# A change to a kernel

A Trainium2 kernel in Tile for eight cores. Each change is traced through the code before it is run; then its result is given, and at the end why.

## The inputs

From the reference program:

~~~python
D_MODEL = 1024
BATCH = 1
SEQ = 512
DEPTH = 2
RET_HEAD_DIM = 128
RET_WIDTH = D_MODEL // 2
RET_HEADS = RET_WIDTH // RET_HEAD_DIM
HGRN_HEAD_DIM = 128
HGRN_WIDTH = D_MODEL - RET_WIDTH
HGRN_HEADS = HGRN_WIDTH // HGRN_HEAD_DIM
MIX_WIDTH = RET_WIDTH + HGRN_WIDTH
IN_WIDTHS = [RET_WIDTH] * 4 + [HGRN_WIDTH] * 5
IN_COLS = sum(IN_WIDTHS)
RET_CHUNK = 128
HGRN_CHUNK = 64
ROPE_BASE = 10000.0
N_EXPERTS = 16
CAPACITY_FACTOR = 2
EXPERT_FF = 1024
NORM_EPS = 1e-6
kernel_name = "hymba_style_retention_hgrn2_expert_choice_encoder"
_drawn_inputs = setup_float32
def setup_float32(seed: int = 0) -> dict:
    key = jax.random.key(0)
    ks = jax.random.split(key, 14)
    f32 = jnp.float32
    x = jax.random.normal(ks[0], (BATCH, SEQ, D_MODEL), f32)
    norm1_g = 1.0 + 0.02 * jax.random.normal(ks[1], (DEPTH, D_MODEL), f32)
    w_in = jax.random.normal(ks[2], (DEPTH, D_MODEL, IN_COLS), f32) * D_MODEL ** -0.5
    ret_norm_g = 1.0 + 0.02 * jax.random.normal(ks[3], (DEPTH, RET_WIDTH), f32)
    hgrn_norm_g = 1.0 + 0.02 * jax.random.normal(ks[4], (DEPTH, HGRN_WIDTH), f32)
    w_out = jax.random.normal(ks[5], (DEPTH, MIX_WIDTH, D_MODEL), f32) * MIX_WIDTH ** -0.5
    lower_bounds = 0.1 * jax.random.normal(ks[6], (DEPTH, HGRN_WIDTH), f32)
    norm2_g = 1.0 + 0.02 * jax.random.normal(ks[7], (DEPTH, D_MODEL), f32)
    w_router = jax.random.normal(ks[8], (DEPTH, D_MODEL, N_EXPERTS), f32) * D_MODEL ** -0.5
    w_gate = jax.random.normal(ks[9], (DEPTH, N_EXPERTS, D_MODEL, EXPERT_FF), f32) * D_MODEL ** -0.5
    w_up = jax.random.normal(ks[10], (DEPTH, N_EXPERTS, D_MODEL, EXPERT_FF), f32) * D_MODEL ** -0.5
    w_down = jax.random.normal(ks[11], (DEPTH, N_EXPERTS, EXPERT_FF, D_MODEL), f32) * EXPERT_FF ** -0.5
    final_norm_g = 1.0 + 0.02 * jax.random.normal(ks[12], (D_MODEL,), f32)
    return {"x": x, "norm1_g": norm1_g, "w_in": w_in, "ret_norm_g": ret_norm_g,
            "hgrn_norm_g": hgrn_norm_g, "w_out": w_out, "lower_bounds": lower_bounds,
            "norm2_g": norm2_g, "w_router": w_router, "w_gate": w_gate, "w_up": w_up,
            "w_down": w_down, "final_norm_g": final_norm_g}
def setup_float32(seed=0):
    import zlib
    import numpy as np
    out = dict(_drawn_inputs(seed))
    spreads = {}
    factors = {'ret_norm_g': 8.966,
     'hgrn_norm_g': 8.664,
     'lower_bounds': 7.022,
     'final_norm_g': 8.324,
     'norm2_g': 4.857}
    for name, (base, spread) in spreads.items():
        noise = np.random.default_rng([zlib.crc32(name.encode()), seed]).standard_normal(out[name].shape)
        drawn = base * np.exp(spread * noise) if base else spread * noise
        out[name] = __import__('jax').numpy.asarray(drawn.astype(out[name].dtype))
    for name, factor in factors.items():
        out[name] = (out[name] * factor).astype(out[name].dtype)
    return out
def setup_inputs():
    return {k: jnp.asarray(v).astype(jnp.bfloat16) for k, v in setup_float32(0).items()}
~~~

## The kernel

This version passes the check below. Parts that the changes do not touch are left out, as marked.

~~~python
import math
import numpy as np
import ml_dtypes
from contextlib import ExitStack
from concourse import mybir
import concourse.bass as bass
BF = mybir.dt.bfloat16
F16 = mybir.dt.float16
F32 = mybir.dt.float32
AF = mybir.ActivationFunctionType
OP = mybir.AluOpType
AX = mybir.AxisListType
SYNC = mybir.DependencyInfo(mybir.DependencyClass.Sync, mybir.DependencyReason.DATA)
G8 = [list(range(8))]
# ... lines 15 to 22 left out
def core_tables():
# ... lines 24 to 26 left out
    for c in range(8):
# ... lines 28 to 30 left out
        D = D.reshape(2, 128, 256).transpose(1, 0, 2).reshape(128, 512)
        edge = np.exp(lg * (a if h else 256 - a))
        ang = (256 * h + a)[None, :] * inv[:, None]
# ... lines 34 to 40 stand in the diff
            for part in range(3):
                r = 16 * part + 2 * c + e
                sel[r, e * 128:(e + 1) * 128] = 1.0
                sel[r, 256 + e * 64:256 + (e + 1) * 64] = 1.0
                sel[r, 384 + e] = 1.0
        f.append(np.concatenate([cos, sin, hc, np.broadcast_to(edge, (128, 256)), D], 1))
        b.append(sel)
# ... lines 48 to 58 left out
def kernel(tc, ins, outs):
    nc = tc.nc
    V, A, P, T, S = nc.vector, nc.scalar, nc.gpsimd, nc.tensor, nc.sync
    pid = nc.partition_id()
    head = pid // 2
    hf = pid % 2
    ctf, ctb = core_tables()
    stf, stb = shared_tables()
    ccf_d = nc.inline_tensor(ctf, name="core_f")
# ... lines 68 to 70 left out
    def gate(dma, after):
        if after is not None:
            tc.add_manual_dep(dma.ins, after.ins.name, SYNC, reason="dma slot")
        return dma
    with tc.sbuf_pool(name="sb", bufs=1) as sb, tc.psum_pool(name="ps", bufs=8) as pp, ExitStack() as stack:
        mp = stack.enter_context(tc.sbuf_pool(name="mix0", bufs=1))
        def ps(name="ps"):
            return pp.tile([128, 512], F32, name=name, tag="ps")
        def load_tables_set(after=None):
# ... lines 80 to 88 left out
        A.dma_start(out=cb[:], in_=cb_d[:, :])
        for t in range(2):
            S.dma_start(out=xin[:, t, :], in_=ins["x"][0, bass.ds(256 * hf + 128 * t, 128), :])
        A.dma_start(out=g8[:], in_=ins["norm1_g"][0].rearrange("(k p) -> k p", p=128))
        idB, onesB, NL = cb[:, 0:128], cb[:, 128:192], cb[:, 192:320]
        WIN_ORDER = (5, 6, 4, 1, 2, 7, 0, 8, 3)
        def load_win(l, after=None, mid=None):
            w = sb.tile([128, 8, 9, 128], BF, name="win", tag="W")
            src = ins["w_in"][l].rearrange("(k p) c -> p k c", p=128)
            for j, g in enumerate(WIN_ORDER):
                o = head * 128 + g * 512
                if j == 4 and mid is not None:
                    mid()
                gate(S.dma_start(out=w[:, :, j, :], in_=src[:, :, bass.ds(o, 128)]), after)
            return w
# ... lines 104 to 110 left out
        def load_half(l, n, pool, bufs, after):
            u, e, f = KEYS[n]
            t = pool.tile([128, 8, 512], BF, name="wexp", tag="wexp", bufs=bufs)
            gate(S.dma_start(out=t[:], in_=ins[NMS[u]][l, e].rearrange("(k p) c -> p k c", p=128)[:, :, f * 512:(f + 1) * 512]), after)
            wexp[l][KEYS[n]] = t
        ccf = sb.tile([128, 1286], F32, name="ccf")
        win = load_win(0, mid=lambda: S.dma_start(out=ccf[:], in_=ccf_d[bass.ds(pid, 1), :, :].rearrange("o p f -> p (o f)")))
        cs = sb.tile([128, 643], F32, name="cs")
        S.dma_start(out=cs[:], in_=cs_d[:, :])
# ... lines 120 to 126 stand in the diff
        pairM = cs[:, 0:128]
        iota64, inv128, epsc = cs[:, 128:129], cs[:, 129:130], cs[:, 130:131]
        mA = cs[:, 131:387].rearrange("p (d t) -> p d t", d=2)
        mL = cs[:, 387:643].rearrange("p (d t) -> p d t", d=2)
        selB = [ccb[:, e * 128:(e + 1) * 128] for e in range(2)]
# ... lines 132 to 144 stand in the diff
                S.dma_start(out=t[c * 64:(c + 1) * 64, :], in_=src[c * 512:(c + 1) * 512].partition_broadcast(64))
            return t
        wr = []
        g2 = []
        for l in range(2):
            w = sb.tile([128, 8, 16], BF, name=f"wr{l}")
            S.dma_start(out=w[:], in_=ins["w_router"][l].rearrange("(k p) c -> p k c", p=128))
            wr.append(w)
            g2.append(gain(ins["norm2_g"][l], f"g2_{l}"))
        g1 = gain(ins["norm1_g"][1], "g1_1")
# ... lines 155 to 160 stand in the diff
        junk = sb.tile([128, 512], F32, name="junk")
        colf = sb.tile([128, 6], F32, name="colf")
        idF = sb.tile([128, 128], F32, name="idF")
        idH = sb.tile([128, 128], F16, name="idH")
        lb1 = sb.tile([128, 2], F32, name="lb1")
        def rstd_of(acc_ap, n, nparts=128):
            r = sb.tile([128, 1], F32, name="rstd", tag="rstd", bufs=3)
            A.activation(r[:], acc_ap, AF.Ln, scale=1.0 / n, bias=epsc)
            A.activation(r[:], r[:], AF.Exp, scale=-0.5)
            return r
        def norm(gb, pool):
            ss = sb.tile([128, 1], F32, name="ss", tag="ss", bufs=2)
            A.activation(junk[:], h[:], AF.Square, accum_out=ss[:])
            q = ps()
            T.matmul(q[:, 0:1], pairM, ss[:], start=True, stop=True)
            r = rstd_of(q[:, 0:1], 1024)
# ... lines 177 to 183 stand in the diff
                else:
                    V.tensor_tensor(hl[:, 1, :], xf[:], hl[:, 0, :], OP.subtract)
# ... lines 186 to 203 stand in the diff
            QK = mp.tile([128, 3, 2, 2, 256], F32, name="QK")
            P.memset(QK[:], 0.0)
            xa = mp.tile([128, 2, 8, 256], BF, name="xa", tag="xa")
            if l == 0:
                r4 = sb.tile([128, 2], F32, name="r4")
                gcol = sb.tile([128, 8], F32, name="gcol")
                epsc0 = sb.tile([128, 1], F32, name="epsc0")
                rowR = mp.tile([128, 256], F32, name="rowR")
                dg = mp.tile([128, 2, 128], F32, name="dg", tag="q128")
# ... lines 213 to 216 left out
                for t in range(2):
# ... lines 218 to 222 left out
                    xg32 = mp.tile([128, 8, 128], F32, name="xg32", tag=("exs", "post")[t])
                    for kh in range(2):
                        ks = slice(4 * kh, 4 * kh + 4)
                        hi = xa[:, 0, ks, t * 128:(t + 1) * 128]
                        V.tensor_tensor(xg32[:, ks, :], q[:, ks, :], gcol[:, ks].unsqueeze(2).to_broadcast([128, 4, 128]), OP.mult)
                        A.activation(hi, xg32[:, ks, :], AF.Copy)
                        (V if kh == 0 else P).tensor_tensor(xa[:, 1, ks, t * 128:(t + 1) * 128], xg32[:, ks, :], hi, OP.subtract)
                A.activation(r4[:], r4[:], AF.Ln, scale=1.0 / 1024, bias=epsc0)
                A.activation(r4[:], r4[:], AF.Exp, scale=-0.5)
                for t in range(2):
# ... lines 233 to 254 stand in the diff
                lbf = colf[:, 4:6]
                V.tensor_tensor(lbm[:], lbf[:, 0:1], lbf[:, 1:2], OP.max)
                V.tensor_scalar(lbf, lbf, lbm[:], None, OP.subtract)
                A.activation(lbf, lbf, AF.Exp)
                V.tensor_tensor(lbm[:], lbf[:, 0:1], lbf[:, 1:2], OP.add)
# ... lines 260 to 262 left out
            if l == 0:
                V.tensor_copy(idH[:], idB)
            def proj(ps_ap, g, t0, t1):
# ... lines 266 to 272 stand in the diff
            proj(zFB[:, 256:512], 1, 0, 256)
            if l == 0:
                rps = ps("rps")
                for t in range(2):
                    T.matmul(rps[:, t * 128:(t + 1) * 128], onesF[:, 0:128], dg[:, t, :], start=True, stop=True)
                A.activation(rowR[:], rps[:, 0:256], AF.Copy)
                rope_tab = mp.tile([128, 2, 256], F32, name="ropet", tag="xL0")
                cosr, sinr = rope_tab[:, 0, :], rope_tab[:, 1, :]
                P.tensor_tensor(cosr, cosT, rowR[:], OP.mult)
# ... lines 282 to 294 left out
            zz = mp.tile([128, 4, 768], F32, name="zz", tag="big")
            z, ez, sg = zz[:, 0, :], zz[:, 1, :], zz[:, 2, :]
            lf = zz[:, 3, 0:512]
            kk = zz[:, 0, 0:512]
            q2 = mp.tile([128, 256], F32, name="q2", tag="q2")
# ... lines 300 to 309 left out
            else:
                A.activation(sg[:, fl], sg[:, fl], AF.Exp, scale=-1.0)
                V.tensor_scalar(lf, sg[:, fl], lb1[:, 1:2], lb1[:, 0:1], OP.mult, OP.add)
                A.activation(lf, lf, AF.Ln)
                V.scalar_tensor_tensor(kk, sg[:, fl], lb1[:, 1:2], ez[:, fl], OP.mult, OP.mult)
            pf = mp.tile([128, 2, 257], F32, name="pf", tag="pf")
            V.memset(pf[:, :, 0:1], 0.0)
            for d in range(2):
                V.tensor_tensor_scan(pf[:, d, 1:257], onesF[:], lf[:, d * 256:(d + 1) * 256], 0.0, OP.mult, OP.add)
            pflat = pf[:].rearrange("p d t -> p (d t)")
            tv = pflat[:, 1:513].rearrange("p (d t) -> p d t", d=2)
# ... lines 321 to 340 stand in the diff
                V.tensor_tensor(t2[64:128, :], src[0:64, :], sinr[0:64, :], OP.mult)
                V.tensor_tensor(dst, src, cosr, OP.mult)
                P.tensor_tensor(dst, dst, t2[:], OP.add)
            kT = mp.tile([128, 256], F32, name="kT", tag="kT")
            rope(kT[:], zqk[:, 256:512])
            vt = []
            for s in range(2):
                vp = ps("vp")
# ... lines 349 to 362 left out
            sst, sall = exs[:, 2, :], exs[:, 3:11, :]
# ... lines 364 to 366 left out
            for s in range(2):
                T.transpose(kxp[:, s * 128:(s + 1) * 128], kT[:, s * 128:(s + 1) * 128], idF[:])
                T.transpose(kxp[:, 256 + s * 128:384 + s * 128], kE[:, s * 128:(s + 1) * 128], idF[:])
            for s in range(2):
                A.activation(kx[:, s * 128:(s + 1) * 128], kxp[:, s * 128:(s + 1) * 128], AF.Copy, scale=wcol[:, s:s + 1])
            V.tensor_copy(kx[:, 256:512], kxp[:, 256:512])
            gp = ps("gp")
            proj(gp[:, 0:256], 7, 0, 256)
            stp = ps("stp")
            for y in range(2):
                for s in range(2):
# ... lines 378 to 386 stand in the diff
                            tv.rearrange("p d (b u) -> p d b u", u=16),
                            pf[:, 0:2, 8:257:16].unsqueeze(3).to_broadcast([128, 2, 16, 16]), OP.subtract)
            V.tensor_scalar(x2f, x2f, -42.0, 42.0, OP.max, OP.min)
            ep = mp.tile([128, 2, 256], F32, name="ep", tag="ep")
            em = mp.tile([128, 2, 256], F32, name="em", tag="em")
            A.activation(ep[:], xA[:], AF.Exp)
            A.activation(em[:], xA[:], AF.Exp, scale=-1.0)
            P.tensor_tensor(ep[:, 0, :], ep[:, 0, :], q2[:], OP.mult)
            V.tensor_tensor(em[:, 0, :], em[:, 0, :], k2[:, 0, :], OP.mult)
# ... lines 396 to 398 left out
            for b in range(2):
                sl = slice(b * 128, (b + 1) * 128)
                T.matmul(bA[:, b * 128:(b + 1) * 128], em[:, 0, sl], ep[:, 0, sl], start=True, stop=True)
                T.matmul(bA[:, 256 + b * 128:256 + (b + 1) * 128], ep[:, 1, sl], em[:, 1, sl], start=True, stop=True)
            bB = ps("bB")
            bC = ps("bC")
            for li, L in enumerate((16, 32, 64, 128)):
                ns = 128 // L
                tvL = tv.rearrange("p d (s z u) -> p d s z u", z=2, u=L)
# ... lines 408 to 416 stand in the diff
                    q128 = mp.tile([128, 2, 2, 256], F32, name="q128", tag="q128")
                    qt, kt = q128[:, 0, :, :], q128[:, 1, :, :]
                qv = qt.rearrange("p d (s z u) -> p d s z u", z=2, u=L)
                kv = kt.rearrange("p d (s z u) -> p d s z u", z=2, u=L)
                qs = q2[:].rearrange("p (s z u) -> p s z u", z=2, u=L)
                ks = k2.rearrange("p d (s z u) -> p d s z u", z=2, u=L)
                for d in range(2):
                    zq, zk = 1 - d, d
                    P.tensor_tensor(qv[:, d, :, zq, :], xv[:, d, :, zq, :], qs[:, :, zq, :], OP.mult)
                    V.tensor_tensor(kv[:, d, :, zk, :], xv[:, d, :, zk, :], ks[:, d, :, zk, :], OP.mult)
                if li < 3:
                    for b in range(2):
                        sl = slice(b * 128, (b + 1) * 128)
                        if li < 2:
                            dst = bB[:, li * 256 + b * 128:li * 256 + (b + 1) * 128]
                        else:
                            dst = bC[:, b * 384:b * 384 + 128]
# ... lines 434 to 440 left out
            qW = mp.tile([128, 256], F32, name="qW", tag="qW")
            P.tensor_tensor(xE[:, 0, :], xE[:, 0, :], q2[:], OP.mult)
            P.tensor_tensor(qW[:], qT[:], wrow, OP.mult)
            post = mp.tile([128, 3072], F32, name="post", tag="post")
            sh = post[:, 0:512].rearrange("p (s t) -> p s t", s=2)
            sr = post[:, 512:1024].rearrange("p (s t) -> p s t", s=2)
            m1 = post[:, 1024:1536].rearrange("p (d b t) -> p d b t", d=2, b=2)
            m2 = post[:, 1536:2048].rearrange("p (d b t) -> p d b t", d=2, b=2)
# ... lines 449 to 456 stand in the diff
            V.tensor_tensor(sr, rp[:].rearrange("p (s t) -> p s t", s=2), Dret, OP.mult)
            V.tensor_tensor(m1, bA[:].rearrange("p (d b t) -> p d b t", d=2, b=2),
                            mA.unsqueeze(2).to_broadcast([128, 2, 2, 128]), OP.mult)
            V.tensor_tensor(m2, bB[:].rearrange("p (d b t) -> p d b t", d=2, b=2),
                            mL.unsqueeze(2).to_broadcast([128, 2, 2, 128]), OP.mult)
            P.tensor_tensor(m2[:, 0], m2[:, 0], m2[:, 1], OP.add)
            V.tensor_tensor(m1[:, 0], m1[:, 0], m1[:, 1], OP.add)
            for b in range(2):
                A.activation(sh[:, b, (1 - b) * 128:(2 - b) * 128], bC[:, 128 + b * 128:256 + b * 128], AF.Copy)
                V.tensor_tensor(m1[:, 0, b, :], m1[:, 0, b, :], bC[:, b * 384:b * 384 + 128], OP.add)
                V.tensor_tensor(sh[:, b, b * 128:(b + 1) * 128], m1[:, 0, b, :], m2[:, 0, b, :], OP.add)
            gz = mp.tile([128, 512], F32, name="gz", tag="gz")
            ge = mp.tile([128, 512], F32, name="ge", tag="ge")
            gn = normed(gp[:], 2, "gn", "xA")
            V.tensor_scalar(gz[:], gn, -80.0, None, OP.max)
            A.activation(ge[:], gz[:], AF.Exp, scale=-1.0)
            A.activation(ge[:], ge[:], AF.Ln, bias=1.0)
# ... lines 474 to 481 stand in the diff
            T.matmul(ro[:, 0:256], so[:, 0:128], qW[:], start=False, stop=True)
            A.activation(sq[:, 0:256], ro[:, 0:256], AF.Square)
            ho = ps("ho")
            T.matmul(ho[:, 0:256], so[:, 128:256], xE[:, 0, :], start=True, stop=False)
            for s in range(2):
                T.matmul(ho[:, 0:256], vt[s][:, 128:256], sh[:, s, :], start=False, stop=(s == 1))
            msq = ps("msq")
            T.matmul(msq[:, 0:256], onesF[:, 0:128], sq[:, 0:256], start=True, stop=True)
            A.activation(sq[:, 256:512], ho[:, 0:256], AF.Square)
            msh = ps("msh")
            T.matmul(msh[:, 0:256], onesF[:, 0:128], sq[:, 256:512], start=True, stop=True)
            rr = mp.tile([128, 256], F32, name="rr", tag="em")
            A.activation(rr[:], msq[:, 0:256], AF.Ln, scale=1.0 / 128, bias=epsc)
            A.activation(rr[:], rr[:], AF.Exp, scale=-0.5)
# ... lines 496 to 547 stand in the diff
                xf = norm(g2[l], mo)
# ... lines 549 to 556 stand in the diff
                    for k in range(8):
                        T.matmul(lg[0:64, 0:16], xT2[:, a, k, :], wr[l][:, k, :], start=(n == 0), stop=(n == 15))
                        n += 1
                af = mo.tile([64, 16], F32, name="af", tag="af")
                a3 = mo.tile([64, 3, 16], BF, name="a3", tag="a3")
                am = mo.tile([64, 2], F32, name="am", tag="am")
                V.reduce_max(am[:, 0:1], lg[0:64, 0:16], AX.X, negate=True)
                A.activation(af[:], lg[0:64, 0:16], AF.Exp, bias=am[:, 0:1], accum_out=am[:, 1:2])
# ... lines 565 to 567 left out
                V.tensor_tensor(af[:], af[:], a3[:, 0, :], OP.subtract)
                V.tensor_copy(a3[:, 1, :], af[:])
                V.tensor_tensor(a3[:, 2, :], af[:], a3[:, 1, :], OP.subtract)
                afp = pp.tile([48, 64], BF, name="afp", tag="ps")
                T.transpose(afp[:], a3[:].rearrange("p a e -> p (a e)"), idB[0:64, 0:64])
# ... lines 573 to 583 stand in the diff
                    T.matmul(cp[:, 2 * j:2 * j + 2], aN[:, 128 * j:128 * j + 128], sel2, start=True, stop=True)
                ac = mo.tile([128, 8], F32, name="ac", tag="ac")
                V.tensor_copy(ac[:], cp[:, 0:8])
                arp, arS = [], []
                for e in range(2):
                    ar = ps("ar")
                    T.matmul(ar[:], selB[e], aR, start=True, stop=True)
                    a_s = mo.tile([128, 512], F32, name="arS", tag="arS", bufs=2)
                    A.activation(a_s[:], ar[:], AF.Copy)
                    arp.append(ar)
                    arS.append(a_s)
                aes = ps("aes")
                T.matmul(aes[:], selS, aR, start=True, stop=True)
                rk = ps("rk")
                for e in range(2):
                    for j in range(4):
                        cm = mo.tile([128, 512], BF, name="cm", tag="cm", bufs=3)
# ... lines 601 to 624 stand in the diff
                A.activation(Pm[:, 0:4, :], pd[:, 0:4, :], AF.Copy)
                V.tensor_copy(Pm[:, 4:8, :], pd[:, 4:8, :])
                gt = mo.tile([128, 1], F32, name="gt", tag="gt")
                xe = mo.tile([128, 8, 128], F16, name="xe", tag="xe")
                for j in range(4):
                    gx = [ps("gx0"), ps("gx1")]
                    for r in range(8):
                        for c in range(2):
                            T.matmul(gx[c][:, 0:128], xg[c * 64:(c + 1) * 64, r, j * 128:(j + 1) * 128],
                                     Pm[c * 64:(c + 1) * 64, r, :], start=(r == 0), stop=(r == 7))
                    A.activation(xe[:, j, :], gx[0][:, 0:128], AF.Copy)
                    V.tensor_copy(xe[:, 4 + j, :], gx[1][:, 0:128])
# ... lines 637 to 645 stand in the diff
                                         wexp[l][u, e, f][:, k, :], start=(k == 0), stop=(k == 7))
                    s_ = A.activation(junk[:], gu[0][:], AF.Silu)
                    V.tensor_tensor(hid[:, f * 512:(f + 1) * 512], junk[:], gu[1][:], OP.mult)
                    return s_
                def turn(f):
                    hp = pp.tile([128, 4, 128], F16, name="hp", tag="ps")
                    for k in range(4):
                        T.transpose(hp[:, k, :], hid[:, (4 * f + k) * 128:(4 * f + k + 1) * 128], idH[:])
                    V.tensor_copy(hT[:, 4 * f:4 * f + 4, :], hp[:])
                yp = [ps("yp0"), ps("yp1")]
                def down(f, k0):
                    for k in range(k0, k0 + 4):
                        for e in range(2):
# ... lines 659 to 666 stand in the diff
                down(0, 4)
                down(1, 4)
                load_tables_set(silu)
                ydt = F16
                na = 1
                yh = mo.tile([128, na, 1024], F16, name="yh", tag="yh")
                ys = [mo.tile([128, 8, 256], ydt, name="ys", tag=tg) for tg in ("xg", "ys")]
                yr = mo.tile([128, 2, 8, 256], ydt, name="yr", tag="yr")
                for f in range(2):
                    sl = slice(f * 512, (f + 1) * 512)
                    if f == 0:
# ... lines 678 to 717 stand in the diff
~~~

## The check

Each version is built for the chip and then run in the instruction-level simulator with its race detector on. The run must end, and the outputs must be finite and agree with the reference within bounds. A version can fail by a data race, a semaphore race, a deadlock, NaN or inf, wrong values, a read of memory that it has not written, or a refusal by the build. The simulator fills memory that was never written with NaN and refuses most reads of bytes that still belong to an earlier tile. Tile gives a tile its slot at its first write; tiles of one tag take their slots in the order in which the code first writes them, while other ready work may be reordered; a deadlock over slots is found when the kernel is built.

## Change 1, to the kernel above

~~~diff
--- before.py
+++ after.py
@@ -34,7 +34,7 @@
         cos = np.concatenate([np.cos(ang), np.cos(ang)], 0)
         sin = np.concatenate([np.sin(ang), -np.sin(ang)], 0)
         hc = np.zeros((128, 6))
-        hc[:, 0], hc[:, 1], hc[:, 2] = h, 1 - h, -(1 - h)
+        hc[:, 0], hc[:, 1], hc[:, 2] = h, 1 - h, 2 * h - 1
         hc[:, 4:6] = edge.reshape(2, 128).T * 128.0 ** -0.5
         sel = np.zeros((128, 386))
         for e in range(2):
@@ -120,7 +120,7 @@
         ccb = sb.tile([48, 386], BF, name="ccb")
         S.dma_start(out=ccb[:], in_=ccb_d[bass.ds(pid, 1), 0:48, :].rearrange("o p f -> p (o f)"))
         cosT, sinT = ccf[:, 0:256], ccf[:, 256:512]
-        h1c, h0c, h0n = (ccf[:, 512 + j:513 + j] for j in range(3))
+        h1c, h0c, sgn = (ccf[:, 512 + j:513 + j] for j in range(3))
         wcol = ccf[:, 516:518]
         wrow = ccf[:, 518:774]
         Dret = ccf[:, 774:1286].rearrange("p (s t) -> p s t", s=2)
@@ -132,13 +132,12 @@
         selS, sel2 = ccb[:, 256:384], ccb[:, 384:386]
         xb = sb.tile([128, 512], BF, name="xb")
         for c in range(2):
-            S.dma_start(out=xb[c * 64:(c + 1) * 64, :], in_=ins["x"][0, bass.ds(256 * hf + 64 * head, 64), c * 512:(c + 1) * 512])
+            for z in range(2):
+                S.dma_start(out=xb[c * 64 + z * 32:c * 64 + z * 32 + 32, :], in_=ins["x"][0, bass.ds(256 * z + 32 * pid, 32), c * 512:(c + 1) * 512])
         colb = sb.tile([128, 6], BF, name="colb")
         for l in range(2):
             for j, nm in enumerate(("ret_norm_g", "hgrn_norm_g")):
                 S.dma_start(out=colb[:, 2 * l + j:2 * l + j + 1], in_=ins[nm][l, bass.ds(head * 128, 128)].rearrange("(p o) -> p o", o=1))
-        for n in range(5):
-            load_half(0, n, sb, 9, None)
         def gain(src, nm):
             t = sb.tile([128, 512], BF, name=nm)
             for c in range(2):
@@ -155,6 +154,8 @@
         gfin = gain(ins["final_norm_g"], "gfin")
         for l in range(2):
             S.dma_start(out=colb[:, 4 + l:5 + l], in_=ins["lower_bounds"][l, bass.ds(head * 128, 128)].rearrange("(p o) -> p o", o=1))
+        for n in range(2):
+            load_half(0, n, sb, 9, None)
         onesF = sb.tile([128, 256], F32, name="onesF")
         P.memset(onesF[:], 1.0)
         h = sb.tile([128, 512], F32, name="h")
@@ -177,7 +178,7 @@
             xf = pool.tile([128, 512], F32, name="xf", tag="xf")
             V.scalar_tensor_tensor(xf[:], h[:], r[:], gb[:], OP.mult, OP.mult)
             return xf
-        def transposed(xf, pool, hl, xT, send):
+        def transposed(xf, pool, hl, dst, after=None):
             for a in range(2):
                 if a == 0:
                     A.activation(hl[:, 0, :], xf[:], AF.Copy)
@@ -186,18 +187,18 @@
                 q = pp.tile([128, 4, 128], BF, name="psT", tag="ps")
                 for j in range(4):
                     T.transpose(q[:, j, :], hl[:, a, j * 128:(j + 1) * 128], idB)
-                src = q[:].rearrange("p j (c i) -> p j c i", c=2)
-                dst = xT[:, a, :, :].rearrange("p (c j) i -> p j c i", c=2)
-                if a == 0:
-                    V.tensor_copy(dst, src)
-                else:
-                    A.activation(dst, src, AF.Copy)
-                send(a)
-        def bcast_all(dst, src, **kw):
-            with tc.collective(replica_groups=G8, shared_outs=[dst], sems=1) as c:
-                (recv,) = c.sems
-                inc = c.remote_dma_broadcast_einops(dst, src, remote_sem=recv, **kw)
-                c.wait_inc(recv, inc, acquire=[dst])
+                qv = q[:].rearrange("p j (c z i) -> p c j z i", c=2, z=2)
+                V.tensor_copy(dst(a, 0), qv[:, 0])
+                A.activation(dst(a, 1), qv[:, 1], AF.Copy)
+                if after is not None:
+                    after(a)
+        def exchange(*parts):
+            with tc.collective(replica_groups=G8, shared_outs=[p[0] for p in parts], sems=len(parts)) as c:
+                incs = [c.remote_dma_broadcast_einops(dst, src, remote_sem=sem, **kw) for sem, (dst, src, kw) in zip(c.sems, parts)]
+                for sem, inc, p in zip(c.sems, incs, parts):
+                    c.wait_inc(sem, inc, acquire=[p[0]])
+        GATHER = dict(repeat="R p f -> S p R f")
+        TO_ALL = dict(rearrange="R p S f -> S p R f")
         for l in range(2):
             if l == 1:
                 mp = stack.enter_context(tc.sbuf_pool(name="mix1", bufs=1))
@@ -233,22 +234,26 @@
                     V.tensor_scalar(dg[:, t, :], idB, r4[:, t:t + 1], None, OP.mult)
                 V.tensor_copy(idF[:], idB)
             else:
-                allT = mp.tile([128, 2, 8, 512], BF, name="allT", tag="big")
+                allT = mp.tile([128, 2, 8, 8, 32], BF, name="allT", tag="allT")
                 hl = mp.tile([128, 2, 512], BF, name="hl", tag="xL", bufs=2)
-                xT = mp.tile([128, 2, 8, 64], BF, name="xT", tag="ep")
+                xT = mp.tile([128, 2, 4, 2, 8, 32], BF, name="xT", tag="xT")
                 xf = norm(g1, mp)
-                transposed(xf, mp, hl, xT, lambda a: bcast_all(
-                    allT[:, a], xT[:, a].rearrange("p k i -> p (k i)"), repeat="R p f -> S p R f"))
-                a6 = allT[:].rearrange("p a (q z) (k i) -> p a q z k i", z=2, i=64)
+                def copies(a):
+                    x1 = xT[:, a, 0].rearrange("p z k i -> p (z k i)")
+                    A.activation(xT[:, a, 1].rearrange("p z k i -> p (z k i)"), x1, AF.Copy)
+                    V.tensor_copy(xT[:, a, 2:4].rearrange("p q z k i -> p q (z k i)"), x1.unsqueeze(1).to_broadcast([128, 2, 512]))
+                transposed(xf, mp, hl, lambda a, c: xT[:, a, 0, :, 4 * c:4 * c + 4, :].rearrange("p z j i -> p j z i"), copies)
+                exchange(*[(allT[:, a].rearrange("p r k i -> p r (k i)"), xT[:, a].rearrange("p q z k i -> p (q z) (k i)"), TO_ALL)
+                           for a in range(2)])
                 for a in range(2):
-                    for q4 in range(4):
-                        src = a6[:, a, q4, bass.ds(hf, 1), :, :].rearrange("p o k i -> p (o k) i")
-                        dst = xa[:, a, :, q4 * 64:q4 * 64 + 64]
-                        if q4 % 2 == 0:
-                            got = V.tensor_copy(dst, src)
+                    for s in range(2):
+                        src = allT[:, a, 4 * s:4 * s + 4, :, :].rearrange("p r k i -> p k r i")
+                        dst = xa[:, a, :, s * 128:(s + 1) * 128].rearrange("p k (r i) -> p k r i", r=4)
+                        if a == 0:
+                            got = P.tensor_copy(dst, src)
                         else:
                             A.activation(dst, src, AF.Copy)
-                for n in range(8):
+                for n in range(1, 6):
                     load_half(1, n, sb, 9, got)
                 V.tensor_copy(colf[:, 4:6], colb[:, 4:6])
                 lbm = sb.tile([128, 1], F32, name="lbm")
@@ -266,7 +271,8 @@
                 n = 0
                 for a in range(2):
                     for k in range(8):
-                        T.matmul(ps_ap, win[:, k, g, :], xa[:, a, k, t0:t1], start=(n == 0), stop=(n == 15))
+                        rhs = xa[:, a, k, :] if l == 0 else allT[:, a, :, k, :]
+                        T.matmul(ps_ap, win[:, k, g, :], rhs, start=(n == 0), stop=(n == 15))
                         n += 1
             zFB = ps("zFB")
             proj(zFB[:, 0:256], 0, 0, 256)
@@ -321,20 +327,15 @@
             k2 = kk.rearrange("p (d t) -> p d t", d=2)
             xE = mp.tile([128, 2, 256], F32, name="xE", tag="xE")
             kE = mp.tile([128, 256], F32, name="kE", tag="kE")
-            V.tensor_scalar(xE[:, 1, :], tv[:, 0, :], pf[:, 0, 256:257], h0n, OP.subtract, OP.mult)
-            V.scalar_tensor_tensor(xE[:, 1, :], tv[:, 1, :], h1c, xE[:, 1, :], OP.mult, OP.add)
-            V.tensor_scalar(xE[:, 0, :], tv[:, 1, :], pf[:, 1, 256:257], h0n, OP.subtract, OP.mult)
-            V.scalar_tensor_tensor(xE[:, 0, :], tv[:, 0, :], h1c, xE[:, 0, :], OP.mult, OP.add)
-            A.activation(xE[:], xE[:], AF.Exp)
-            V.tensor_scalar(kE[:], k2[:, 0, :], h0c, None, OP.mult)
-            V.scalar_tensor_tensor(kE[:], k2[:, 1, :], h1c, kE[:], OP.mult, OP.add)
-            V.tensor_tensor(kE[:], kE[:], xE[:, 1, :], OP.mult)
+            b2 = mp.tile([128, 2], F32, name="b2", tag="b2")
+            V.tensor_scalar(b2[:], pf[:, :, 256], h0c, None, OP.mult)
+            A.activation(xE[:, 1, :], tv[:, bass.ds(hf, 1), :].rearrange("p o t -> p (o t)"), AF.Exp, scale=sgn, bias=b2[:, 0:1])
+            A.activation(xE[:, 0, :], tv[:, bass.ds(1 - hf, 1), :].rearrange("p o t -> p (o t)"), AF.Exp, scale=sgn, bias=b2[:, 1:2])
+            V.tensor_tensor(kE[:], k2[:, bass.ds(hf, 1), :].rearrange("p o t -> p (o t)"), xE[:, 1, :], OP.mult)
             zq = normed(zqk[:, 0:256], 1, "zq", "zq")
             sigmoid_chain(zq, slice(512, 768))
             A.activation(sg[:, 512:768], sg[:, 512:768], AF.Exp, scale=-1.0)
-            hqn = zz[:, 3, 512:768]
-            A.activation(hqn, zq, AF.Copy, scale=128.0 ** -0.5)
-            P.tensor_tensor(q2[:], hqn, sg[:, 512:768], OP.mult)
+            V.scalar_tensor_tensor(q2[:], zq, 128.0 ** -0.5, sg[:, 512:768], OP.mult, OP.mult)
             def rope(dst, src):
                 t2 = mp.tile([128, 256], F32, name="t2", tag="t2")
                 V.tensor_tensor(t2[0:64, :], src[64:128, :], sinr[64:128, :], OP.mult)
@@ -378,9 +379,10 @@
                     T.matmul(stp[:, y * 128:(y + 1) * 128], kx[:, y * 256 + s * 128:y * 256 + (s + 1) * 128],
                              vt[s][:, y * 128:(y + 1) * 128], start=(s == 0), stop=(s == 1))
             A.activation(sst, stp[:, 0:256], AF.Copy)
-            bcast_all(sall, sst, repeat="R p f -> S p R f")
+            exchange((sall, sst, GATHER))
             proj(gp[:, 256:512], 8, 0, 256)
             wout = load_wout(l)
+            so = mp.tile([128, 256], F32, name="so", tag="so")
             xA = mp.tile([128, 2, 256], F32, name="xA", tag="xA")
             x2f = xA[:].rearrange("p d t -> p (d t)")
             V.tensor_tensor(xA[:].rearrange("p d (b u) -> p d b u", u=16),
@@ -408,9 +410,16 @@
                 mid = pf[:, 0:2, L:257:2 * L].unsqueeze(3).to_broadcast([128, 2, ns, L])
                 x = mp.tile([128, 2, 256], F32, name="xL", tag="xL", bufs=2)
                 xv = x[:].rearrange("p d (s z u) -> p d s z u", z=2, u=L)
-                V.tensor_tensor(xv[:, :, :, 1, :], tvL[:, :, :, 1, :], mid, OP.subtract)
-                V.tensor_tensor(xv[:, :, :, 0, :], mid, tvL[:, :, :, 0, :], OP.subtract)
-                A.activation(x[:], x[:], AF.Exp)
+                if li < 3:
+                    V.tensor_tensor(xv[:, :, :, 1, :], tvL[:, :, :, 1, :], mid, OP.subtract)
+                    V.tensor_tensor(xv[:, :, :, 0, :], mid, tvL[:, :, :, 0, :], OP.subtract)
+                    A.activation(x[:], x[:], AF.Exp)
+                else:
+                    nm = mp.tile([128, 2], F32, name="nm", tag="nm")
+                    V.tensor_scalar(nm[:], pf[:, :, 128], -1.0, None, OP.mult)
+                    for d in range(2):
+                        A.activation(x[:, d, 0:128], tv[:, d, 0:128], AF.Exp, scale=-1.0, bias=pf[:, d, 128:129])
+                        A.activation(x[:, d, 128:256], tv[:, d, 128:256], AF.Exp, bias=nm[:, d:d + 1])
                 if li < 3:
                     qt, kt = QK[:, li, 0, :, :], QK[:, li, 1, :, :]
                 else:
@@ -449,8 +458,7 @@
             sq = post[:, 2048:2560]
             mx = post[:, 2560:3072].rearrange("p (y t) -> p y t", y=2)
             if l == 0:
-                P.tensor_copy(h[:], xb[:])
-                P.tensor_copy(colf[:, 0:4], colb[:, 0:4])
+                A.activation(colf[:, 0:4], colb[:, 0:4], AF.Copy)
             rp = ps("rp")
             for s in range(2):
                 T.matmul(rp[:, s * 256:(s + 1) * 256], kT[:, s * 128:(s + 1) * 128], qT[:], start=True, stop=True)
@@ -474,8 +482,9 @@
             A.activation(ge[:], ge[:], AF.Exp, scale=-1.0)
             V.scalar_tensor_tensor(gz[:, 0:256], gn[:, 0:256], colf[:, 2 * l + 1:2 * l + 2], ge[:, 0:256], OP.mult, OP.mult)
             V.scalar_tensor_tensor(gz[:, 256:512], gn[:, 256:512], colf[:, 2 * l:2 * l + 1], ge[:, 256:512], OP.mult, OP.mult)
-            so = mp.tile([128, 256], F32, name="so", tag="so")
-            V.tensor_copy(so[:], sall[:, bass.ds(2 * head + 1 - hf, 1), :].rearrange("p o f -> p (o f)"))
+            stt_in = V.tensor_copy(so[:], sall[:, bass.ds(2 * head + 1 - hf, 1), :].rearrange("p o f -> p (o f)"))
+            if l == 0:
+                load_half(0, 2, sb, 9, stt_in)
             ro = ps("ro")
             for s in range(2):
                 T.matmul(ro[:, 0:256], vt[s][:, 0:128], sr[:, s, :], start=(s == 0), stop=False)
@@ -496,52 +505,41 @@
             V.tensor_tensor(mx[:, 1, :], ho[:, 0:256], gz[:, 0:256], OP.mult)
             V.tensor_tensor(mx[:, 0, :], ro[:, 0:256], gz[:, 256:512], OP.mult)
             V.tensor_tensor(mx[:, 0, :], mx[:, 0, :], rr[:], OP.mult)
-            exb = mp.tile([128, 3840], F32, name="exb", tag="big")
-            ab32, rb32 = exb[:, 0:1536], exb[:, 1536:3072]
-            ab = ab32.bitcast(BF).rearrange("p (q z f) -> p q z f", q=4, z=2)
-            rb = rb32.bitcast(BF).rearrange("p (r f) -> p r f", r=8)
-            mr = exb[:, 3072:3840].bitcast(BF).rearrange("p (q f) -> p q f", q=4)
+            exb = mp.tile([128, 2304], F32, name="exb", tag="big")
+            ab32, rb32 = exb[:, 0:768].rearrange("p (r f) -> p r f", r=8), exb[:, 768:1536].rearrange("p (r f) -> p r f", r=8)
+            ab, rb = ab32.bitcast(BF), rb32.bitcast(BF)
+            mr = exb[:, 1536:2048].bitcast(BF).rearrange("p (q m z i) -> p q m z i", q=4, m=4, z=2)
+            mrs = exb[:, 2048:2304].rearrange("p (r i) -> p r i", r=8)
+            V.tensor_copy(ab32[:, :, 64:96], msh[:, 0:256].rearrange("p (r i) -> p r i", r=8))
             for y in (1, 0):
-                mq = mx[:, y, :].rearrange("p (q i) -> p q i", q=4)
-                hi = [ab[:, :, z2, (2 * y) * 64:(2 * y + 1) * 64] for z2 in range(2)]
-                lo = [ab[:, :, z2, (2 * y + 1) * 64:(2 * y + 2) * 64] for z2 in range(2)]
-                A.activation(hi[0], mq, AF.Copy)
-                V.tensor_tensor(lo[0], mq, hi[0], OP.subtract)
-                P.tensor_tensor(lo[1], mq, hi[0], OP.subtract)
-                A.activation(hi[1], mq, AF.Copy)
-            for z2 in range(2):
-                dq = ab[:, :, z2, 256:384].bitcast(F32)
-                sv = msh[:, 0:256].rearrange("p (q i) -> p q i", q=4)
-                if z2 == 0:
-                    V.tensor_copy(dq, sv)
-                else:
-                    A.activation(dq, sv, AF.Copy)
-            bcast_all(rb32.rearrange("p (r f) -> p r f", r=8), ab32.rearrange("p (r f) -> p r f", r=8), rearrange="R p S f -> S p R f")
-            rv = rb.rearrange("p (q z) f -> p q z f", z=2)[:, :, bass.ds(hf, 1), :].rearrange("p q o f -> p q (o f)")
-            mixed = V.tensor_copy(mr[:, :, 0:256], rv[:, :, 0:256])
-            A.activation(mr[:, :, 256:384].bitcast(F32), rv[:, :, 256:384].bitcast(F32), AF.Copy)
-            sp = ps("sp")
-            for q4 in range(4):
-                T.matmul(sp[0:64, 0:1], mr[:, q4, 256:384].bitcast(F32), inv128, start=(q4 == 0), stop=(q4 == 3))
-            s64 = sb.tile([128, 1], F32, name="s64", tag="s64")
-            V.memset(s64[64:128, :], 0.0)
-            V.tensor_copy(s64[0:64, :], sp[0:64, 0:1])
+                mq = mx[:, y, :].rearrange("p (r i) -> p r i", r=8)
+                hi = ab[:, :, 64 * y:64 * y + 32]
+                A.activation(hi, mq, AF.Copy)
+                V.tensor_tensor(ab[:, :, 64 * y + 32:64 * y + 64], mq, hi, OP.subtract)
+            exchange((rb32, ab32, TO_ALL))
+            rv = rb[:, :, 0:128].rearrange("p (q z) (m i) -> p z q m i", z=2, m=4)
+            mixed = V.tensor_copy(mr[:, :, :, 0, :], rv[:, 0])
+            A.activation(mr[:, :, :, 1, :], rv[:, 1], AF.Copy)
+            P.tensor_copy(mrs, rb32[:, :, 64:96])
             op = [ps("op0"), ps("op1")]
             for y in (1, 0):
                 n = 0
                 for q4 in range(4):
                     for a in range(2):
                         for c in range(2):
-                            T.matmul(op[y][c * 64:(c + 1) * 64, :], mr[:, q4, (y * 2 + a) * 64:(y * 2 + a + 1) * 64],
+                            T.matmul(op[y][c * 64:(c + 1) * 64, :], mr[:, q4, 2 * y + a, :, :].rearrange("p z i -> p (z i)"),
                                      wout[:, y * 4 + q4, c * 512:(c + 1) * 512], start=(n == 0), stop=(n == 7))
                         n += 1
                 if y == 1:
-                    sp2 = ps("sp2")
-                    T.matmul(sp2[:, 0:1], pairM, s64[:], start=True, stop=True)
-                    rh = rstd_of(sp2[:, 0:1], 512)
-                    V.scalar_tensor_tensor(h[:], op[1][:], rh[:], h[:], OP.mult, OP.add)
+                    sp = ps("sp")
+                    for c in range(2):
+                        for q4 in range(4):
+                            T.matmul(sp[c * 64:(c + 1) * 64, 0:1], mrs[:, 2 * q4:2 * q4 + 2, :].rearrange("p z i -> p (z i)"), inv128,
+                                     start=(q4 == 0), stop=(q4 == 3))
+                    rh = rstd_of(sp[:, 0:1], 512)
+                    V.scalar_tensor_tensor(h[:], op[1][:], rh[:], (xb if l == 0 else h)[:], OP.mult, OP.add)
             V.tensor_tensor(h[:], h[:], op[0][:], OP.add)
-            for n in range(5 if l == 0 else 8, 9):
+            for n in range(3, 6) if l == 0 else range(6, 9):
                 load_half(l, n, sb, 9, mixed)
             stack.pop_all().close()
             with tc.sbuf_pool(name=f"moe{l}", bufs=1) as mo:
@@ -549,8 +547,12 @@
                 hl2 = mo.tile([128, 2, 512], BF, name="hl2", tag="hl")
                 xT2 = mo.tile([128, 2, 8, 64], BF, name="xT2", tag="xT")
                 x16 = mo.tile([128, 512], F16, name="x16", tag="x16")
-                transposed(xf, mo, hl2, xT2, lambda a: None)
                 P.tensor_copy(x16[:], xf[:])
+                transposed(xf, mo, hl2, lambda a, c: xT2[:, a, 4 * c:4 * c + 4, :].rearrange("p j (z i) -> p j z i", z=2))
+                xg = mo.tile([128, 8, 512], F16, name="xg", tag="xg")
+                if l == 1:
+                    for n in range(9, 12):
+                        load_half(l, n, mo, 3, mixed)
                 lg = ps("lg")
                 n = 0
                 for a in range(2):
@@ -573,11 +575,15 @@
                 aTm = mo.tile([48, 64], BF, name="aTm", tag="aTm")
                 V.tensor_copy(aTm[:], afp[:])
                 aT = mo.tile([48, 8, 64], BF, name="aT", tag="aT")
-                bcast_all(aT[:], aTm[:], repeat="R p f -> S p R f")
-                xg = mo.tile([128, 8, 512], F16, name="xg", tag="xg")
-                bcast_all(xg[:], x16[:], repeat="R p f -> S p R f")
+                exchange((xg[:], x16[:], GATHER), (aT[:], aTm[:], GATHER))
                 aN = mo.tile([48, 512], BF, name="aN", tag="aN")
-                V.tensor_copy(aN[:].rearrange("p (z q i) -> p z q i", z=2, q=4), aT[:].rearrange("p (q z) i -> p z q i", z=2))
+                seen = V.tensor_copy(aN[:].rearrange("p (z r i) -> p z r i", z=2, r=8), aT[:].rearrange("p r (z i) -> p z r i", z=2))
+                if l == 0:
+                    for n in range(6, 9):
+                        load_half(l, n, sb, 9, seen)
+                    for n in range(9, 12):
+                        load_half(l, n, mo, 3, seen)
+                    win = load_win(1, seen)
                 aR = aN[:]
                 cp = ps("cp")
                 for j in range(4):
@@ -601,24 +607,20 @@
                         col = ac[:, 2 * j + e:2 * j + e + 1]
                         d0, d1 = 128 * j, 128 * j + 128
                         V.scalar_tensor_tensor(cm[:, d0:d1], arS[e][:, d0:d1], col, NL, OP.subtract, OP.is_lt)
-                        R = P if e == 1 and j in (1, 2) else V
+                        R = P if e == 1 else V
                         if j > 0:
                             R.tensor_scalar(cm[:, 0:d0], arS[e][:, 0:d0], col, None, OP.is_lt)
                         if j < 3:
                             R.tensor_scalar(cm[:, d1:512], arS[e][:, d1:512], col, None, OP.is_le)
                         T.matmul(rk[e * 64:(e + 1) * 64, :], onesB, cm[:], start=(j == 0), stop=(j == 3))
                 PT = mo.tile([128, 512], BF, name="PT", tag="PT")
-                sel = V.tensor_scalar(PT[:], rk[:], iota64, None, OP.is_equal)
-                for n in range(9, 12):
-                    load_half(l, n, mo, 3, sel)
-                if l == 0:
-                    win = load_win(1, sel)
+                V.tensor_scalar(PT[:], rk[:], iota64, None, OP.is_equal)
                 pd = pp.tile([128, 8, 128], BF, name="pd", tag="ps")
                 PTd = mo.tile([128, 8, 2, 64], BF, name="PTd", tag="hl")
-                pv = PT[:].rearrange("p (z q i) -> p q z i", z=2, q=4)
-                pdv = PTd[:].rearrange("p (q z) a i -> p q z a i", z=2)
-                V.tensor_copy(pdv[:, :, :, 0, :], pv)
-                P.tensor_copy(pdv[:, :, :, 1, :], pv)
+                pv = PT[:].rearrange("p (z r i) -> p r z i", z=2, r=8)
+                pdv = PTd[:].rearrange("p r a (z i) -> p r a z i", z=2)
+                V.tensor_copy(pdv[:, :, 0], pv)
+                P.tensor_copy(pdv[:, :, 1], pv)
                 for r in range(8):
                     T.transpose(pd[:, r, :], PTd[:, r, :, :].rearrange("p a i -> p (a i)"), idB)
                 Pm = mo.tile([128, 8, 128], BF, name="Pm", tag="xf")
@@ -637,9 +639,11 @@
                 V.scalar_tensor_tensor(junk[:], aes[:], 1.0, PT[:], OP.mult, OP.mult, accum_out=gt[:])
                 hid = mo.tile([128, 1024], F16, name="hid", tag="hid")
                 hT = mo.tile([128, 8, 128], F16, name="hT", tag="hT")
-                def gate_up(f):
+                def gate_up(f, between=None):
                     gu = [ps("gpx"), ps("upx")]
                     for u in range(2):
+                        if u == 1 and between is not None:
+                            between()
                         for k in range(8):
                             for e in range(2):
                                 T.matmul(gu[u][e * 64:(e + 1) * 64, :], xe[:, k, e * 64:(e + 1) * 64],
@@ -659,8 +663,7 @@
                             T.matmul(yp[f][e * 64:(e + 1) * 64, :], hT[:, k, e * 64:(e + 1) * 64],
                                      wexp[l][2, e, f][:, k, :], start=(k == 0), stop=(k == 7))
                 gate_up(0)
-                silu = gate_up(1)
-                turn(0)
+                silu = gate_up(1, lambda: turn(0))
                 down(0, 0)
                 down(1, 0)
                 turn(1)
@@ -678,40 +681,34 @@
                         V.tensor_scalar(yh[:, 0, sl], yp[f][:], gt[:], None, OP.mult)
                     else:
                         A.activation(yh[:, 0, sl], yp[f][:], AF.Copy, scale=gt[:])
-                ya = mo.tile([128, 2, 512], F32, name="ya", tag="ya")
                 for w in range(2):
                     for r2 in range(4):
                         yq = ps("yq")
                         for u in range(2):
                             r = 2 * r2 + u
-                            tk = 256 * (r % 2) + 64 * (r // 2)
-                            for a in range(na):
-                                for c in range(2):
-                                    T.matmul(yq[c * 64:(c + 1) * 64, u * 256:(u + 1) * 256], PT[:, tk:tk + 64],
-                                             yh[:, a, c * 512 + w * 256:c * 512 + (w + 1) * 256], start=(a == 0), stop=(a == na - 1))
+                            for c in range(2):
+                                T.matmul(yq[c * 64:(c + 1) * 64, u * 256:(u + 1) * 256], PTd[:, r, 0, :],
+                                         yh[:, 0, c * 512 + w * 256:c * 512 + (w + 1) * 256], start=True, stop=True)
                         dst = ys[w][:, 2 * r2:2 * r2 + 2, :].rearrange("p r f -> p (r f)")
                         if r2 % 2 == 0:
                             A.activation(dst, yq[:], AF.Copy)
                         else:
                             V.tensor_copy(dst, yq[:])
-                    bcast_all(yr[:, w], ys[w][:], rearrange="R p S f -> S p R f")
+                exchange(*[(yr[:, w], ys[w][:], TO_ALL) for w in range(2)])
+                for w in range(2):
                     hw = h[:, w * 256:(w + 1) * 256]
-                    yv = yr[:, w].rearrange("p r f -> p (r f)")
-                    V.tensor_tensor(ya[:, 0], yv[:, 0:512], yv[:, 512:1024], OP.add)
-                    P.tensor_tensor(ya[:, 1], yv[:, 1024:1536], yv[:, 1536:2048], OP.add)
-                    V.tensor_tensor(hw, hw, ya[:, 0, 0:256], OP.add)
-                    V.tensor_tensor(hw, hw, ya[:, 0, 256:512], OP.add)
-                    V.tensor_tensor(hw, hw, ya[:, 1, 0:256], OP.add)
-                    V.tensor_tensor(hw, hw, ya[:, 1, 256:512], OP.add)
+                    yt = ps("yt")
+                    for r in range(8):
+                        T.matmul(yt[:, 0:256], idH[:], yr[:, w, r, :], start=(r == 0), stop=(r == 7))
+                    add = V.tensor_tensor(hw, hw, yt[:, 0:256], OP.add)
+                    if l == 0 and w == 0:
+                        load_half(1, 0, sb, 9, add)
         xf = norm(gfin, sb)
         fo = sb.tile([128, 512], BF, name="fo")
         V.tensor_copy(fo[:], xf[:])
         fa = sb.tile([128, 8, 512], BF, name="fa", tag="W")
-        bcast_all(fa[:], fo[:], repeat="R p f -> S p R f")
-        ov = outs[0][0].rearrange("(z q i) (c f) -> c z i q f", z=2, q=4, c=2)
-        fv = fa[:].rearrange("p (q z) f -> p z q f", z=2)
-        n = 0
+        exchange((fa[:], fo[:], GATHER))
+        ov = outs[0][0].rearrange("(z r i) (c f) -> c z i r f", z=2, r=8, c=2)
         for c in range(2):
-            for z2 in range(2):
-                (S if n % 2 == 0 else A).dma_start(out=ov[c, z2], in_=fv[c * 64:(c + 1) * 64, z2])
-                n += 1
+            for z in range(2):
+                (S if z == 0 else A).dma_start(out=ov[c, z], in_=fa[c * 64 + z * 32:c * 64 + z * 32 + 32])
~~~

### Trace

**Step 1. Hunks in order.**
- `core_tables`: column 2 of `hc` becomes `2*h-1`, read as `sgn`.
- `xb` is loaded as two 32-token pieces per core. `load_half(0, ...)` is spread over later points.
- `transposed` takes a `dst(a, c)`. `bcast_all` becomes `exchange` with one semaphore per part.
- Layer 1 input: `allT` moves from tag "big" to its own tag, `xT` from "ep" to its own, and `proj` reads `allT`.
- `xE`, `kE`, `q2` and the `li == 3` factors are rewritten. `so` moves earlier.
- `exb` shrinks to 2304 floats, `s64` goes, and `sp` covers 128 partitions.
- MoE: two two-part exchanges, new `PTd` order, `ya` replaced by matmuls on `idH`. The output DMA is reordered.

**Step 2. Token map.** Core `pid` holds tokens `256*z + 32*pid + i` on partition `c*64 + z*32 + i`. `xT[:, a, q, z]` viewed as `(q z)` sends slot S=2q+z to core S, so z equals the receiver's `hf`. `allT[:, a, r, k, i]` is then token `256*hf + 32*r + i`. For r=0, 3, 7 the local times start at 0, 96 and 224, the order `proj` and `xa` need. Features are `k = 4c + j`, matching the transposes. The layout holds.

**Step 3. Who writes every slot of `xT`?** Slot q=0 comes from the two copies in `transposed`, for k 0..3 and 4..7. `copies(a)` fills q=1 on ScalarE and q=2,3 on VectorE. All eight destinations are written before `exchange` names them.

**Step 4. `xE` algebra.** `b2 = pf[:, :, 256] * h0c`. With h=0, `sgn` is -1: `xE[:, 1]` is exp(pf0[256] - tv0), as the old `h0n` line gave. With h=1, `sgn` is 1 and b2 is 0: exp(tv1). `xE[:, 0]` takes `tv[1-hf]` and `b2[:, 1:2]`, also equal. `kE` picks `k2[hf]`. For `li == 3`, the mid is `pf[:, d, 128]`: the first half is exp(mid - tv), the second exp(tv - mid) through `nm`. For `xE`, scale and bias are [128,1] operands, which the Trainium skill's ScalarE page allows.

**Step 5. Mixer exchange.** Slot r of `ab32` is 96 floats: bf16 columns 0..127 hold hi/lo of both y, and floats 64..95 hold `msh`. The writes 64y..64y+31 and 64y+32..64y+63 cover bf16 0..127 exactly. Source R=2q+z supplies head q, half z. `mr` orders (z i), so the output partition `c*64 + z*32 + i` agrees with `xb`. `sp` is written on partitions 0..63 and 64..127, so removing the `s64` memset leaves no unwritten byte. At layer 0, `h` is first written from `xb`.

**Step 6. MoE and output.** `aN` is arranged `(z r i)`, natural token order. `PTd[:, r, a, (z i)]` matches the rows of `xg` at rank r, and `yq` uses `PTd[:, r, 0, :]`, its sender order. No later tile of tag "hl" is printed. `yt` sums eight ranks through fp16 `idH`, set at layer 0. The output is `(z r i)` again. These close.

**Step 7. Weight slots.** Layer 0 first writes halves 0, 1, then 2, 3..5, 6..8: nine in `sb`, nine slots. `load_half(1, 0, ...)` comes after the last down matmuls of layer 0, and 1..5 follow `got`. Slot order agrees with release order. `turn(0)` between the two halves of `gate_up(1)` reads `hid[:, 0:512]`, written by `gate_up(0)`. No cycle shows.

**Step 8. Does layer 1 still fit?** `allT` was 2*8*512*2 = 16384 B under "big". Now "big" is set by `zz`, 4*768*4 = 12288. New `allT` is 2*8*8*32*2 = 8192 in its own tag. `xT` is 2*4*2*8*32*2 = 8192 in its own tag, where its 2048 B formerly shared "ep". Net growth in `mix1` is 12288 B, so the sum is needed.

Pool `sb`: "W" 8*9*128*2 = 18432; "wexp" 9*8192 = 73728; `ccf` 5144; `cs` 2572; `ccb` 772; `cb` 640 (320 bf16 columns seen); `xb` 1024; `wr` 512; four gains 4096; `onesF` 1024; `h` 2048; `junk` 2048; `idF` 512; `idH` 256; `xf` 2048; `fo` 1024. Total 115880, before small columns.

Pool `mix1`: QK 12288, xa 8192, allT 8192, xL 4096, xT 8192, xf 2048, big 12288, q2 1024, pf 2056, xE 2048, kE 1024, t2 1024, kT 1024, xA 2048, ep 2048, em 2048, q128 4096, qW 1024, post 12288, gz 2048, ge 2048, so 1024. These make 92168. `exs` has at least 11 rows of 256 fp32 by its slices, 11264: 103432. Its allocation line is left out, but its bytes count in whichever pool holds it.

Sum: 115880 + 103432 = 219312 B. `qT` and the two `vt` tiles add about 3072, with allocations unseen.

**Step 9. Against which limit?** The Trainium skill's SBUF page gives 224 KiB active and about 208 KiB usable after the descriptor scratch, 212992 B. The sum is about 6400 B over on the counted tiles and about 9400 over with `qT` and `vt`. The same count without the change is 219312 - 12288 = 207024, about 210100 with `qT` and `vt`, which fits. Could a tag be counted twice? "exs" and "post" are each counted once; `rr` rides on "em" and `gn` on "xA". `wout` was not counted, since its allocation is unseen. Could `mix1` overlap `mix0`? `stack.pop_all().close()` ends `mix0` before, so only one mixer pool was counted.

**Step 10. Correction on certainty.** The excess exists only if the 16 KiB scratch is reserved in this build. Against the whole 224 KiB, 229376 B, the sum would fit. The kernel's printed lines do not release that scratch, and the tight earlier total agrees with the smaller limit.

**Step 11. Remaining operand checks.** `allT[:, a, :, k, :]` is a moving operand of 8 runs of 32 bf16 elements, 256 columns, into 256 fp32 of one bank; the Trainium skill does not forbid a two-level free pattern. `q2` takes at most one PSUM input, `zq`. GpSimd's new copies read `allT`, `rb32` and `PT`, all SBUF.

**Step 12. Weighing.** Layout, algebra, slot order and first writes all close. The one surviving finding is space: two new 8 KiB tags in `mix1` carry layer 1 past the usable size, met when the pool is placed during the build, before any instruction runs. The forecast is a refusal for lack of space. The doubt lies in the exact limit and the unseen allocations.

Verdict before the run: the build refuses it (chance of passing: 36 in 100).

### Result

The version was refused by the build.

~~~text
ValueError: Not enough space for pool "mix1" with 104.09375 kb per partition, max_allocated=0 in MemoryType.SB. There was 94 kb per partition left
Pool allocated at kernel.py:241
~~~

## Trying a fix

Steps 8 and 12 found it: "mix1" asks for 104.09375 KiB with 94 left, 10.09375 short, and the new tags "allT" and "xT" bring 8 each. One is too little; moving both saves 16. "post" and "big" hold 12 each and are first needed after these tiles' last uses.

~~~diff
--- before.py
+++ after.py
@@ -235,7 +235,7 @@
                 V.tensor_copy(idF[:], idB)
             else:
-                allT = mp.tile([128, 2, 8, 8, 32], BF, name="allT", tag="allT")
+                allT = mp.tile([128, 2, 8, 8, 32], BF, name="allT", tag="post")
                 hl = mp.tile([128, 2, 512], BF, name="hl", tag="xL", bufs=2)
-                xT = mp.tile([128, 2, 4, 2, 8, 32], BF, name="xT", tag="xT")
+                xT = mp.tile([128, 2, 4, 2, 8, 32], BF, name="xT", tag="big")
                 xf = norm(g1, mp)
                 def copies(a):
~~~

The pool falls to 88.09375 KiB against 94. `post` is written after `proj(gp[:, 256:512], 8, 0, 256)`, the last printed reader of `allT`, and that projection needs nothing from `post`. `zz` waits only for the sends out of `xT`, so no slot cycle shows. The risks are a left-out tile of tag "post" or "big" in layer 1, and a later fault in layer 1 that the refusal hid. Both seem smaller than the gain. Chance of passing: 82 in 100.

The patched version passed the check.

The pass confirms that both moves close the shortage and that no slot cycle, wrong value or race follows in the simulator; it was not run on a chip. It does not show that either move alone fails. The patch cures the fault for the check and keeps every rewrite of the change. It gives up some freedom: at layer 1 `zz` waits for the sends out of `xT`, and `post` for the projections and copies that read `allT`.

## Why change 1 failed

The rule comes from Tile: each tag reserves the largest tile bearing it, for each of its bufs, and a pool must fit what the live pools leave. In the passing kernel `allT` lay under "big" and `xT` under "ep", so sharing protected those lines: without the growth the pool would need about 92 kb. Besides the two tags, `b2` and `nm` add a 32 B slot each.

On a chip. The build refuses this version, so no program exists and nothing reaches a chip.

The trace in hindsight. The forecast was right, and for the right cause. Steps 8 and 9 decided it by adding the pools in bytes against 208 KiB.

Step 8 is false at "Net growth in `mix1` is 12288 B": it leaves out `b2` and `nm`, so with 32 B slots the growth is 12352 B. The excess of about 9400 B in step 9 was below the real 10336 B. With 3072 B for `qT` and `vt`, `pf` padded to 2080 B, and `b2` and `nm`, the trace's 103432 B becomes 106592 B, the pool's demand exactly. The small columns and the padding in `sb` were uncounted too.

The result agrees with the smaller limit of step 10 but does not prove it: 94 kb left beside the 115880 B counted in `sb` comes to 212136 B, 856 B under 208 KiB. That reading needs `wout` to share a tag such as "W", which is likely but not printed. With a slot of its own in `sb`, 16384 B by its slices, the same 94 kb would fit 224 KiB. The sizes of `qT` and `vt` and the pool of `exs` also rest on left-out allocations. So does the place of `kx`, and of any tile behind `zq`: the exact sum takes both to add no slot of their own to `mix1`.

The trace named no second fault, and the pass of the patched version shows none behind the refusal.

To carry over. When a change takes tiles off a shared tag and gives them tags of their own in a pool that nearly fills SBUF, recompute each tag's maximum and add all live pools, with small padded tiles, against the 208 KiB that the SBUF page calls usable.
